# HGRN2 head: the level loop's scaled query and key factors get two buffers each, and the vector engine prepares the next level ahead of the current mask copy

A Trainium2 kernel in raw Bass, reviewed for correctness before it was run.

## The reference

~~~python
import jax, jax.numpy as jnp
from jax import lax
import numpy as np
D_MODEL = 1024
BATCH = 1
SEQ = 256
DEPTH = 2
DEC_BATCH = 8
DEC_SEQ = 8
PAST_LEN = 2048
PAGE_SIZE = 128
A_HEADS = 8
A_HEAD_DIM = 64
A_WIDTH = A_HEADS * A_HEAD_DIM
DECAY_LORA = 64
AAA_LORA = 64
GATE_LORA = 128
A_PROJ = 3 * A_WIDTH + DECAY_LORA + AAA_LORA + GATE_LORA
B_BLOCKS = 8
B_WIDTH = 512
B_BLOCK = B_WIDTH // B_BLOCKS
CONV_W = 4
LRU_C = 8.0
C_HEADS = 4
C_KDIM = 128
C_VDIM = 128
C_KWIDTH = C_HEADS * C_KDIM
C_WIDTH = C_HEADS * C_VDIM
CHUNK = 64
N_IN = A_PROJ + 2 * B_WIDTH + 2 * C_KWIDTH + 2 * C_WIDTH + 3 * D_MODEL
D_FF = 2816
RMS_EPS = 1e-6
GN_EPS = 64e-5
kernel_name = 'hybrid_rwkv7_rglru_hgrn2_decode_step'
def rmsnorm(x, g):
    xf = x.astype(jnp.float32)
    y = xf * lax.rsqrt(jnp.mean(xf * xf, axis=-1, keepdims=True) + RMS_EPS)
    return (y * g.astype(jnp.float32)).astype(x.dtype)
def swiglu(x, wg, wu, wd):
    return (jax.nn.silu(x @ wg) * (x @ wu)) @ wd
def rwkv7_mixer(p, shift_prev, s0, mu, w0, w2, a0, a2, g2, k_k, k_a, r_k, ln_g, ln_b):
    f32 = jnp.float32
    bsz, t_len, _ = p.shape
    prev = jnp.concatenate([shift_prev[:, None, :].astype(p.dtype), p[:, :-1]], axis=1)
    xs = p + mu * (prev - p)
    r, k, v, w1, a1, g1 = jnp.split(xs, [A_WIDTH, 2 * A_WIDTH, 3 * A_WIDTH, 3 * A_WIDTH + DECAY_LORA, 3 * A_WIDTH + DECAY_LORA + AAA_LORA], axis=-1)
    w = -jax.nn.softplus(-(w0 + jnp.tanh(w1) @ w2).astype(f32)) - 0.5
    decay = jnp.exp(-jnp.exp(w))
    a = jax.nn.sigmoid((a0 + a1 @ a2).astype(f32))
    g = (jax.nn.sigmoid(g1) @ g2).astype(f32)
    hs = (bsz, t_len, A_HEADS, A_HEAD_DIM)
    hp = (A_HEADS, A_HEAD_DIM)
    r = r.astype(f32).reshape(hs)
    k = k.astype(f32).reshape(hs)
    v = v.astype(f32).reshape(hs)
    decay = decay.reshape(hs)
    a = a.reshape(hs)
    kk = k * k_k.astype(f32).reshape(hp)
    kk = kk / jnp.maximum(jnp.sqrt(jnp.sum(kk * kk, axis=-1, keepdims=True)), 1e-12)
    k = k * (1.0 + (a - 1.0) * k_a.astype(f32).reshape(hp))
    def step(s, inp):
        r_t, w_t, k_t, v_t, kk_t, b_t = inp
        s_kk = jnp.einsum('bhvk,bhk->bhv', s, -kk_t)
        s = s * w_t[:, :, None, :] + s_kk[..., None] * b_t[:, :, None, :] + v_t[..., None] * k_t[:, :, None, :]
        return s, jnp.einsum('bhvk,bhk->bhv', s, r_t)
    xs_t = tuple(jnp.moveaxis(z, 1, 0) for z in (r, decay, k, v, kk, kk * a))
    s_last, y = lax.scan(step, s0.astype(f32), xs_t)
    y = jnp.moveaxis(y, 0, 1)
    mean = jnp.mean(y, axis=-1, keepdims=True)
    var = jnp.mean(jnp.square(y - mean), axis=-1, keepdims=True)
    y = (y - mean) * lax.rsqrt(var + GN_EPS) * ln_g.astype(f32).reshape(hp) + ln_b.astype(f32).reshape(hp)
    y = y + jnp.sum(r * k * r_k.astype(f32), axis=-1, keepdims=True) * v
    out = (y.reshape(bsz, t_len, A_WIDTH) * g).astype(p.dtype)
    return out, p[:, -1], s_last
def _lin_combine(earlier, later):
    a1, b1 = earlier
    a2, b2 = later
    return a1 * a2, a2 * b1 + b2
def rglru_mixer(p, conv_prev, h0, conv_w, conv_b, wa, ba, wx, bx, lam):
    f32 = jnp.float32
    bsz, t_len, _ = p.shape
    xb, gb = jnp.split(p, [B_WIDTH], axis=-1)
    xpad = jnp.concatenate([conv_prev.astype(p.dtype), xb], axis=1)
    xc = conv_b
    for j in range(CONV_W):
        xc = xc + xpad[:, j:j + t_len] * conv_w[j]
    xh = xc.reshape(bsz, t_len, B_BLOCKS, B_BLOCK)
    r = jax.nn.sigmoid((jnp.einsum('btgi,gij->btgj', xh, wa).reshape(bsz, t_len, B_WIDTH) + ba).astype(f32))
    i = jax.nn.sigmoid((jnp.einsum('btgi,gij->btgj', xh, wx).reshape(bsz, t_len, B_WIDTH) + bx).astype(f32))
    log_a = -LRU_C * r * jax.nn.softplus(-lam.astype(f32))
    a = jnp.exp(log_a)
    b = jnp.sqrt(-jnp.expm1(2.0 * log_a)) * i * xc.astype(f32)
    a_cum, b_cum = lax.associative_scan(_lin_combine, (a, b), axis=1)
    h = a_cum * h0.astype(f32)[:, None, :] + b_cum
    out = (h * jax.nn.gelu(gb.astype(f32))).astype(p.dtype)
    return out, xpad[:, t_len:], h[:, -1]
def hgrn2_mixer(p, s0, lb, norm_g):
    f32 = jnp.float32
    bsz, t_len, _ = p.shape
    q, fz, iv, gz = jnp.split(p, [C_KWIDTH, 2 * C_KWIDTH, 2 * C_KWIDTH + C_WIDTH], axis=-1)
    q = jax.nn.silu(q.astype(f32)).reshape(bsz, t_len, C_HEADS, C_KDIM)
    f = lb + (1.0 - lb) * jax.nn.sigmoid(fz.astype(f32))
    logf = jnp.log(f).reshape(bsz, t_len, C_HEADS, C_KDIM)
    k = (1.0 - f).reshape(bsz, t_len, C_HEADS, C_KDIM)
    v = iv.astype(f32).reshape(bsz, t_len, C_HEADS, C_VDIM)
    c = min(CHUNK, t_len)
    n_chunks = -(-t_len // c)
    pad = n_chunks * c - t_len
    def to_chunks(z):
        z = jnp.pad(z, ((0, 0), (0, pad), (0, 0), (0, 0)))
        return z.reshape(bsz, n_chunks, c, C_HEADS, -1).transpose(1, 0, 3, 2, 4)
    mask = jnp.tril(jnp.ones((c, c), dtype=bool))
    def step(s, inp):
        q_c, lf_c, k_c, v_c = inp
        g_cum = jnp.cumsum(lf_c, axis=2)
        o_inter = jnp.einsum('bhtk,bhkv->bhtv', q_c * jnp.exp(g_cum), s)
        diff = g_cum[:, :, :, None, :] - g_cum[:, :, None, :, :]
        dec = jnp.exp(jnp.where(mask[:, :, None], diff, -jnp.inf))
        att = jnp.einsum('bhtk,bhsk,bhtsk->bhts', q_c, k_c, dec)
        o = o_inter + jnp.einsum('bhts,bhsv->bhtv', att, v_c)
        g_last = g_cum[:, :, -1:, :]
        s = jnp.exp(g_last)[:, :, 0, :, None] * s + jnp.einsum('bhsk,bhsv->bhkv', k_c * jnp.exp(g_last - g_cum), v_c)
        return s, o
    s_last, o = lax.scan(step, s0.astype(f32), tuple(to_chunks(z) for z in (q, logf, k, v)))
    o = o.transpose(1, 0, 3, 2, 4).reshape(bsz, n_chunks * c, C_HEADS, C_VDIM)[:, :t_len]
    o = o * lax.rsqrt(jnp.mean(o * o, axis=-1, keepdims=True) + RMS_EPS) * norm_g.astype(f32).reshape(C_HEADS, C_VDIM)
    out = (o.reshape(bsz, t_len, C_WIDTH) * jax.nn.silu(gz.astype(f32))).astype(p.dtype)
    return out, s_last
def token_mix(u, l, P, lb_l, s_rwkv, s_shift, s_lru, s_conv, s_hgrn):
    proj = u @ P['w_in'][l]
    pa, pb, pc, pg = jnp.split(proj, [A_PROJ, A_PROJ + 2 * B_WIDTH, A_PROJ + 2 * B_WIDTH + 2 * C_KWIDTH + 2 * C_WIDTH], axis=-1)
    oa, n_shift, n_rwkv = rwkv7_mixer(pa, s_shift, s_rwkv, P['rwkv_mu'][l], P['rwkv_w0'][l], P['rwkv_w2'][l], P['rwkv_a0'][l], P['rwkv_a2'][l], P['rwkv_g2'][l], P['rwkv_k_k'][l], P['rwkv_k_a'][l], P['rwkv_r_k'][l], P['rwkv_ln_g'][l], P['rwkv_ln_b'][l])
    ob, n_conv, n_lru = rglru_mixer(pb, s_conv, s_lru, P['lru_conv_w'][l], P['lru_conv_b'][l], P['lru_wa'][l], P['lru_ba'][l], P['lru_wx'][l], P['lru_bx'][l], P['lru_lam'][l])
    oc, n_hgrn = hgrn2_mixer(pc, s_hgrn, lb_l, P['hgrn_norm_g'][l])
    ga, gb, gc = jnp.split(jax.nn.sigmoid(pg), 3, axis=-1)
    merged = ga * (oa @ P['proj_a'][l]) + gb * (ob @ P['proj_b'][l]) + gc * (oc @ P['proj_c'][l])
    return merged @ P['w_out'][l], (n_rwkv, n_shift, n_lru, n_conv, n_hgrn)
def run_trunk(x, s_rwkv, s_shift, s_lru, s_conv, s_hgrn, P, lb):
    collected = ([], [], [], [], [])
    for l in range(DEPTH):
        h = swiglu(rmsnorm(x, P['ffn1_pre_g'][l]), P['ffn1_wg'][l], P['ffn1_wu'][l], P['ffn1_wd'][l])
        x = x + 0.5 * rmsnorm(h, P['ffn1_post_g'][l])
        m, new = token_mix(rmsnorm(x, P['mix_pre_g'][l]), l, P, lb[l], s_rwkv[l], s_shift[l], s_lru[l], s_conv[l], s_hgrn[l])
        x = x + rmsnorm(m, P['mix_post_g'][l])
        h = swiglu(rmsnorm(x, P['ffn2_pre_g'][l]), P['ffn2_wg'][l], P['ffn2_wu'][l], P['ffn2_wd'][l])
        x = x + 0.5 * rmsnorm(h, P['ffn2_post_g'][l])
        for lst, t in zip(collected, new):
            lst.append(t)
    dt = s_rwkv.dtype
    return x, tuple(jnp.stack(lst, axis=0).astype(dt) for lst in collected)
def setup_inputs(seed: int = 0) -> dict:
    key = jax.random.key(seed)
    ks = iter(jax.random.split(key, 80))
    f32 = jnp.float32
    def nrm(shape, scale):
        return scale * jax.random.normal(next(ks), shape, f32)
    def gain(shape):
        return 1.0 + nrm(shape, 0.05)
    def unif(shape, lo, hi):
        return jax.random.uniform(next(ks), shape, f32, lo, hi)
    D, L = D_MODEL, DEPTH
    inp = {}
    inp['x_prompt'] = nrm((BATCH, SEQ, D), 1.0)
    inp['x_sample'] = nrm((DEC_BATCH, DEC_SEQ, D), 1.0)
    inp['state_rwkv'] = nrm((L, DEC_BATCH, A_HEADS, A_HEAD_DIM, A_HEAD_DIM), 0.1)
    inp['state_shift'] = nrm((L, DEC_BATCH, A_PROJ), 1.0)
    inp['state_lru'] = nrm((L, DEC_BATCH, B_WIDTH), 0.5)
    inp['state_conv'] = nrm((L, DEC_BATCH, CONV_W - 1, B_WIDTH), 1.0)
    inp['state_hgrn'] = nrm((L, DEC_BATCH, C_HEADS, C_KDIM, C_VDIM), 0.5)
    inp['ffn1_pre_g'] = gain((L, D))
    inp['ffn1_post_g'] = gain((L, D))
    inp['ffn1_wg'] = nrm((L, D, D_FF), D ** -0.5)
    inp['ffn1_wu'] = nrm((L, D, D_FF), D ** -0.5)
    inp['ffn1_wd'] = nrm((L, D_FF, D), D_FF ** -0.5)
    inp['mix_pre_g'] = gain((L, D))
    inp['mix_post_g'] = gain((L, D))
    inp['w_in'] = nrm((L, D, N_IN), D ** -0.5)
    inp['rwkv_mu'] = unif((L, A_PROJ), 0.0, 1.0)
    inp['rwkv_w0'] = nrm((L, A_WIDTH), 0.5)
    inp['rwkv_w2'] = nrm((L, DECAY_LORA, A_WIDTH), 0.1)
    inp['rwkv_a0'] = nrm((L, A_WIDTH), 0.1)
    inp['rwkv_a2'] = nrm((L, AAA_LORA, A_WIDTH), 0.1)
    inp['rwkv_g2'] = nrm((L, GATE_LORA, A_WIDTH), GATE_LORA ** -0.5)
    inp['rwkv_k_k'] = 0.85 + nrm((L, A_WIDTH), 0.05)
    inp['rwkv_k_a'] = gain((L, A_WIDTH))
    inp['rwkv_r_k'] = nrm((L, A_HEADS, A_HEAD_DIM), 0.1)
    inp['rwkv_ln_g'] = gain((L, A_WIDTH))
    inp['rwkv_ln_b'] = nrm((L, A_WIDTH), 0.02)
    inp['lru_conv_w'] = nrm((L, CONV_W, B_WIDTH), 0.5)
    inp['lru_conv_b'] = nrm((L, B_WIDTH), 0.02)
    inp['lru_wa'] = nrm((L, B_BLOCKS, B_BLOCK, B_BLOCK), B_BLOCK ** -0.5)
    inp['lru_ba'] = nrm((L, B_WIDTH), 0.02)
    inp['lru_wx'] = nrm((L, B_BLOCKS, B_BLOCK, B_BLOCK), B_BLOCK ** -0.5)
    inp['lru_bx'] = nrm((L, B_WIDTH), 0.02)
    inp['lru_lam'] = unif((L, B_WIDTH), 2.0, 6.0)
    inp['hgrn_lb_logits'] = nrm((L, C_KWIDTH), 1.0)
    inp['hgrn_norm_g'] = gain((L, C_WIDTH))
    inp['proj_a'] = nrm((L, A_WIDTH, D), A_WIDTH ** -0.5)
    inp['proj_b'] = nrm((L, B_WIDTH, D), B_WIDTH ** -0.5)
    inp['proj_c'] = nrm((L, C_WIDTH, D), C_WIDTH ** -0.5)
    inp['w_out'] = nrm((L, D, D), D ** -0.5)
    inp['ffn2_pre_g'] = gain((L, D))
    inp['ffn2_post_g'] = gain((L, D))
    inp['ffn2_wg'] = nrm((L, D, D_FF), D ** -0.5)
    inp['ffn2_wu'] = nrm((L, D, D_FF), D ** -0.5)
    inp['ffn2_wd'] = nrm((L, D_FF, D), D_FF ** -0.5)
    return inp
def reference(x_prompt, x_sample, state_rwkv, state_shift, state_lru, state_conv, state_hgrn,
              ffn1_pre_g, ffn1_post_g, ffn1_wg, ffn1_wu, ffn1_wd,
              mix_pre_g, mix_post_g, w_in,
              rwkv_mu, rwkv_w0, rwkv_w2, rwkv_a0, rwkv_a2, rwkv_g2, rwkv_k_k, rwkv_k_a, rwkv_r_k, rwkv_ln_g, rwkv_ln_b,
              lru_conv_w, lru_conv_b, lru_wa, lru_ba, lru_wx, lru_bx, lru_lam,
              hgrn_lb_logits, hgrn_norm_g,
              proj_a, proj_b, proj_c, w_out,
              ffn2_pre_g, ffn2_post_g, ffn2_wg, ffn2_wu, ffn2_wd):
    P = {
        'ffn1_pre_g': ffn1_pre_g, 'ffn1_post_g': ffn1_post_g, 'ffn1_wg': ffn1_wg, 'ffn1_wu': ffn1_wu, 'ffn1_wd': ffn1_wd,
        'mix_pre_g': mix_pre_g, 'mix_post_g': mix_post_g, 'w_in': w_in,
        'rwkv_mu': rwkv_mu, 'rwkv_w0': rwkv_w0, 'rwkv_w2': rwkv_w2, 'rwkv_a0': rwkv_a0, 'rwkv_a2': rwkv_a2,
        'rwkv_g2': rwkv_g2, 'rwkv_k_k': rwkv_k_k, 'rwkv_k_a': rwkv_k_a, 'rwkv_r_k': rwkv_r_k,
        'rwkv_ln_g': rwkv_ln_g, 'rwkv_ln_b': rwkv_ln_b,
        'lru_conv_w': lru_conv_w, 'lru_conv_b': lru_conv_b, 'lru_wa': lru_wa, 'lru_ba': lru_ba,
        'lru_wx': lru_wx, 'lru_bx': lru_bx, 'lru_lam': lru_lam,
        'hgrn_norm_g': hgrn_norm_g,
        'proj_a': proj_a, 'proj_b': proj_b, 'proj_c': proj_c, 'w_out': w_out,
        'ffn2_pre_g': ffn2_pre_g, 'ffn2_post_g': ffn2_post_g, 'ffn2_wg': ffn2_wg, 'ffn2_wu': ffn2_wu, 'ffn2_wd': ffn2_wd,
    }
    lb_cum = jnp.cumsum(jax.nn.softmax(hgrn_lb_logits.astype(jnp.float32), axis=0), axis=0)
    lb = lb_cum - lb_cum[0]
    bp = x_prompt.shape[0]
    dt = state_rwkv.dtype
    y_prompt, p_st = run_trunk(
        x_prompt,
        jnp.zeros((DEPTH, bp, A_HEADS, A_HEAD_DIM, A_HEAD_DIM), dt),
        jnp.zeros((DEPTH, bp, A_PROJ), dt),
        jnp.zeros((DEPTH, bp, B_WIDTH), dt),
        jnp.zeros((DEPTH, bp, CONV_W - 1, B_WIDTH), dt),
        jnp.zeros((DEPTH, bp, C_HEADS, C_KDIM, C_VDIM), dt),
        P, lb)
    y_sample, s_st = run_trunk(x_sample, state_rwkv, state_shift, state_lru, state_conv, state_hgrn, P, lb)
    return (y_prompt, y_sample, p_st[0], p_st[1], p_st[2], p_st[3], p_st[4], s_st[0], s_st[1], s_st[2], s_st[3], s_st[4])
_drawn_inputs = setup_inputs
def setup_inputs(seed=0):
    import zlib
    import numpy as np
    out = dict(_drawn_inputs(seed))
    spreads = {}
    factors = {'rwkv_k_k': 4.31, 'lru_ba': 8.0, 'lru_bx': 7.509}
    for name, (base, spread) in spreads.items():
        noise = np.random.default_rng([zlib.crc32(name.encode()), seed]).standard_normal(out[name].shape)
        drawn = base * np.exp(spread * noise) if base else spread * noise
        out[name] = __import__('jax').numpy.asarray(drawn.astype(out[name].dtype))
    for name, factor in factors.items():
        out[name] = (out[name] * factor).astype(out[name].dtype)
    return out
~~~

## The kernel before

This version passed the check below.

Parts that the change does not touch are left out, as marked.

~~~python
from contextlib import ExitStack
import numpy as np
import concourse.bass as bass
from concourse import mybir
F32 = mybir.dt.float32
F32R = mybir.dt.float32r
U32 = mybir.dt.uint32
ALU = mybir.AluOpType
ACT = mybir.ActivationFunctionType
AX = mybir.AxisListType
P = 128
D = 1024
KD = D // P
L = 2
TP = 256
NB = 8
TS = 8
T = TP + NB * TS
DFF = 2816
KF = DFF // P
CH = 64
NCH = T // CH
HP = 4
BLK = 2048
EPS = 1e-6
GN_EPS = 64e-5
EM05 = float(np.exp(-0.5))
B_F1, B_A, B_B, B_C, B_G0, B_G1, B_PROJ, B_OUT, B_F2, NBLK = 0, 34, 42, 46, 54, 58, 66, 72, 76, 110
NFF = 2 * (B_A - B_F1)
Q_F1, Q_A, Q_B, Q_C, Q_G0, Q_G1, Q_PROJ, Q_OUT, Q_F2, NPAIR = 0, 26, 34, 38, 46, 50, 58, 70, 74, 100
PARAMS = [("ffn1_pre_g", 8), ("ffn1_post_g", 8), ("mix_pre_g", 8), ("mix_post_g", 8), ("ffn2_pre_g", 8),
# ... lines 32 to 34 left out
PCOL = {}
# ... lines 36 to 39 left out
NPARAM = _n
def constants():
    i = np.arange(P)
    s, t = i[:, None], i[None, :]
    head = (s // CH) == (t // CH)
    batch = (s // TS) == (t // TS)
    parts = {
        "ident": s == t,
        "ones": np.ones((P, P)),
        "blk": head,
# ... lines 50 to 52 left out
        "level": np.concatenate([((s // (2 * h)) == (t // (2 * h))) & (s % (2 * h) < h) & (t % (2 * h) >= h)
                                 for h in (1, 2, 4, 8, 16, 32, 64)], 1),
        "mask_b": ((s % CH) // TS) == np.arange(NB)[None, :],
    }
    tok = np.arange(T)
    seg_a = np.where(tok < TP, tok % CH != 0, tok % TS != 0)
    seg_b = np.where(tok < TP, tok != 0, tok % TS != 0)
    parts["seg_a"] = np.broadcast_to(seg_a, (P, T))
    parts["seg_b"] = np.broadcast_to(seg_b, (P, T))
# ... lines 62 to 66 left out
CONST_AT = constants()[1]
NCONST = sum(w for _, w in CONST_AT.values())
def trunk(nc, xT, wstream, smallw, params, logits, consts, st_shift, st_rwkv, st_lru, st_conv, st_hgrn,
          yT, o_shift, o_rwkv, o_lru, o_conv, o_hgrn):
    ctx = ExitStack()
    with ctx:
        def sb(name, *shape):
            return ctx.enter_context(nc.sbuf_tensor(name, [P, *shape], F32))
        def shared(name, *shape, views=()):
            with ExitStack() as before:
                split = [before.enter_context(nc.sbuf_tensor(n, [P, *s], F32R)) for n, s in views]
            return sb(name, *shape), *split
        def sem(name):
            return ctx.enter_context(nc.semaphore(name))
        cst = sb("cst", NCONST)
        def const(name, *shape):
            a, w = CONST_AT[name]
            v = cst[:, a:a + w]
            return v.rearrange("p (a b) -> p a b", a=shape[0]) if shape else v
        ident, ones, blk, istack = const("ident"), const("ones"), const("blk"), const("istack")
        mask_p, mask_s, level = const("mask_p"), const("mask_s"), const("level", 7)
        mask_b, seg_a, seg_b = const("mask_b"), const("seg_a"), const("seg_b")
# ... lines 89 to 102 left out
        E = sb("E", 5, NCH, P)
        YE = sb("YE", NCH, P)
        epst = sb("epst", 2)
        tmp, *wlo = shared("tmp", 13 * T, views=[("wlo0", (BLK,)), ("wlo1", (BLK,))])
        pair = tmp[:, 0:6 * T].rearrange("p (a t) -> p a t", a=6)
        zs, btok, ktok = (tmp[:, i * T:(i + 2) * T].rearrange("p (c s) -> p c s", c=NCH) for i in (6, 8, 10))
        vtok = tmp[:, 12 * T:13 * T].rearrange("p (c s) -> p c s", c=NCH)
        st = sb("st", NCH, CH)
# ... lines 111 to 117 left out
        ssn = sb("ssn", NB, CH)
        hs = sb("hs", NB, P)
        hsn = sb("hsn", NB, P)
        shift_in = sb("shift_in", 14, NB)
        shift_out = sb("shift_out", 14, NB + 1)
        lru_in = sb("lru_in", 4, NB)
        lru_out = sb("lru_out", 4, NB + 1)
        conv_in = sb("conv_in", 4, NB, 3)
        conv_out = sb("conv_out", 4, NB + 1, 3)
        spc = sb("spc", 6, 4)
        ov, hfh, hfl, *whi = shared("ov", 64, T, views=[("hfh", (KF, T)), ("hfl", (KF, T)), ("whi0", (BLK,)), ("whi1", (BLK,))])
        gs, h32 = ov[:, 60:62, :], ov[:, 62:64, :]
        gate, pbc, oa, lo = ov[:, 0:24, :], ov[:, 24:48, :], ov[:, 48:52, :], ov[:, 52:64, :]
        ob, oc = pbc[:, 0:4, :], pbc[:, 8:12, :]
        pa = gate[:, 0:14, :]
        logd, cum, cumm, kk0, kp, bb, gam, igam, gamm = (gate[:, 14 + i, :] for i in range(9))
        xs, dd = pair[:, 0:3, :], pair[:, 3:6, :]
        kksq, rkr, nrm = (dd[:, i, :] for i in range(3))
        sqf = sq[:, :, :].rearrange("p a t -> p (a t)")
        hof = ho[:, :, :].rearrange("p a t -> p (a t)")
        def chunks(v):
            return v.rearrange("p (c s) -> p c s", c=NCH)
        abq = sqf.rearrange("p (c k s) -> p c k s", c=NCH, k=4)
        ao = [chunks(hof[:, 640 * i:640 * (i + 1)]) for i in range(2)]
        tinv, tinvt = chunks(hof[:, 1280:1920]), chunks(hof[:, 1920:2560])
        y_, ysq = (zs[:, :, :].rearrange("p c s -> p (c s)")[:, i * T:(i + 1) * T] for i in range(2))
        dev, sd = (ktok[:, :, :].rearrange("p c s -> p (c s)")[:, i * T:(i + 1) * T] for i in range(2))
        rsd = btok[:, :, :].rearrange("p c s -> p (c s)")[:, 0:T]
        def streams(v):
            return v.rearrange("p (b v) -> p b v", b=NB)
        ub = streams(zs[:, :, :].rearrange("p c s -> p (c s)")[:, 0:512])
        vb, tmpb = streams(hof[:, 0:512]), streams(hof[:, 640:1152])
        hq, hf, hk = xs[:, 0, :], xs[:, 1, :], xs[:, 2, :]
        pre, suf, gzs = dd[:, 0, :], dd[:, 1, :], dd[:, 2, :]
        qp, ks, att, sgq, sgf, sgz, osb, osq = (ho[:, i, :] for i in range(8))
        vt3 = sqf[:, 0:384].rearrange("p (c v) -> p c v", c=3)
        kt3 = sqf[:, 384:768].rearrange("p (c v) -> p c v", c=3)
        hvb = streams(sqf[:, 768:1792])
        hst = sqf[:, 1792:2048].rearrange("p (b v) -> p b v", b=2)
        hv = ktok[:, :, :].rearrange("p c s -> p (c s)")[:, 0:T]
        hrt = zs[:, :, :].rearrange("p c s -> p (c s)")[:, 0:T]
        hrs = btok[:, :, :].rearrange("p c s -> p (c s)")[:, 0:T]
        XPW = 3 + TP + NB * (3 + TS)
        xp = pair[:, :, :].rearrange("p a t -> p (a t)")[:, 0:4 * XPW].rearrange("p (k n) -> p k n", k=4)
        xc, lr, li, la = sq[:, 0:4, :], sq[:, 4:8, :], ho[:, 0:4, :], ho[:, 4:8, :]
        lth, lb_, lge = lo[:, 0:4, :], lo[:, 4:8, :], lo[:, 8:12, :]
        merged = pbc[:, 12:20, :]
        dps = ctx.enter_context(nc.psum_tensor("dps", [P, 4, 512], F32))
        mx = ctx.enter_context(nc.psum_tensor("mx", [P, 4, 512], F32))
        mx01 = mx[:, 0:2, :].rearrange("p b n -> p (b n)")
        mx23 = mx[:, 2:4, :].rearrange("p b n -> p (b n)")
        names = """const_loaded lg_loaded x_loaded prm_loaded prm_ready sw_loaded shift_loaded lru_loaded ss_loaded hs_loaded
        block_done proj_half x_new sq_ready hi_ready lo_ready uf_ready uh_ready sum_done rt_ready u_ready silu_ready h_ready
        lgexp_in lgexp_out zero_ready eps_ready pa_ready pbc_ready lora_in_ready lora_act_ready lora_done lora_ready
        kk0_ready kksq_ready kn_done norm_ready rkr_ready rk_done cum_ready cumm_ready gam_ready ve_ready
        e_ready abq_done abq_ready tok_done tok_ready ao_ready z_done z_ready pt_done t_ready
        p_done pn_ready u_done uc_ready s_done s_ready y_done ye_ready sp_done spn_ready sr_done sy_done su_done
        suc_ready sst_done ye4_ready yt_done yt_ready mean_done dev_ready devsq_ready var_done sd_ready oa_ready
        ss_stored ssn_ready shift_stored shift_out_ready
        xc_ready lg_done lgate_ready spln_ready lam_ready a_ready b2_ready bs_ready ob_ready
        lru_out_ready lru_stored
        hsig_ready hq_ready att_done qk_ready ht_done ht_ready hkt_ready hst1_done hst1_ready
        hb_ready hst_done o_done osq_ready om_done osd_ready oc_ready hs_stored hsn_ready
        merged_ready y_stored shift_free lru_free ss_free hs_free""".split()
        S = {n: sem(n) for n in names}
        w_loaded = [sem("w_loaded0"), sem("w_loaded1")]
        pair_free = [sem("pair_free0"), sem("pair_free1")]
        def pcol(name, i, n=1):
            a = PCOL[name]
            return prm[:, a + i:a + i + n] if isinstance(i, int) else prm[:, bass.ds(i + a, n)]
        def tiles_at(t, i, n):
            return t[:, i:i + n, :] if isinstance(i, int) else t[:, bass.ds(i, n), :]
        def tile_at(t, i):
            return t[:, i, :] if isinstance(i, int) else t[:, bass.ds(i, 1), :].rearrange("p a t -> p (a t)")
        def wait_block(eng, l, j):
            eng.wait_ge(S["block_done"], l * NBLK + (j + 3))
# ... lines 194 to 222 left out
        def _(pool):
# ... lines 224 to 229 left out
            with pool.Fori(0, L) as l:
# ... lines 231 to 263 left out
                with pool.Fori(0, 4) as p:
                    n = l * 4 + p
                    wait_apart(pool, "oc_ready", n + 1)
                    pool.dma_start(hs[:, :, :], st_hgrn[bass.ds(n, 1)].rearrange("a p b v -> (a p) b v"))\
                        .then_inc(S["hs_loaded"], 16)
                    wait_apart(pool, "hsn_ready", n + 1)
                    pool.dma_start(o_hgrn[bass.ds(n, 1), :, 0:1, :].rearrange("a p b v -> (a p) (b v)"), hst[:, 1, :])\
                        .then_inc(S["hs_stored"], 16)
                    pool.dma_start(o_hgrn[bass.ds(n, 1), :, 1:NB + 1, :].rearrange("a p b v -> (a p) b v"),
# ... lines 273 to 280 left out
        def _(pe):
# ... lines 282 to 306 left out
            def dense(l, b, q, turns, n_in=None):
                with pe.Fori(0, turns) as i:
                    for s in range(2):
                        block_in(l, i + b // 2, s)
                        pair_wait(l, i + q // 2, s)
                        tiles(s, KD, 256, u, s, fresh=None if n_in is None or s else (l, n_in))\
                            .then_inc(S["block_done"], 1)
            def split_tiles(s, kt, hi, lo_, half, first=True, last=True, k0=0, fresh=None):
# ... lines 315 to 324 left out
            def ffn(l, b, q, f):
# ... lines 326 to 328 left out
                with pe.Fori(0, KF // 2) as i:
                    for s in range(2):
                        split_in(i, s)
                        pair_wait(l, i + q // 2, s)
                        split_tiles(s, KD, uh[:, :, :], ul[:, :, :], s, fresh=None if s else (l, 2 * f))\
                            .then_inc(S["block_done"], 1)
                for j in range(12):
                    half, part = j // 3, j % 3
                    pe.wait_ge(S["lo_ready"], l * NFF + (B_A * f + KF + j + 3))
                    if part == 0:
                        pair_wait(l, (q + KF + half) // 2, half % 2)
                    pe.wait_ge(S["h_ready"], l * 22 + (11 * f + 1 + (4, 8, 11)[part]))
                    split_tiles(j % 2, 8 if part < 2 else 6, hfh, hfl, half % 2, first=part == 0, last=part == 2,
                                k0=8 * part).then_inc(S["block_done"], 1)
                    if j in (4, 7, 10):
                        norm_sum(l, 4 * f + 1, (j // 3 - 1,))
# ... lines 345 to 351 left out
            def attention(l, p, chunks_):
                n = l * HP + p
                for c in chunks_:
                    if c >= 2:
                        pe.wait_ge(S["abq_ready"], n * 5 + (c - 1))
                    pe.matmul(mx[:, c % 2, 0:256], E[:, 2, c, :], E[:, 0:2, c, :], start=True, stop=True,
                              skip_group_check=True)
                    pe.matmul(mx[:, c % 2, 256:512], E[:, 3, c, :], E[:, 0:2, c, :], start=False, stop=True,
                              skip_group_check=True).then_inc(S["abq_done"], 1)
            def rwkv_pair(l, p, more):
# ... lines 362 to 371 left out
                for c in range(NCH):
                    m = pe.transpose(mx23[:, c * P:(c + 1) * P], E[:, 2, c, :], ident)
                m.then_inc(S["tok_done"], 1)
                pe.wait_ge(S["abq_ready"], n * 5 + 5)
                for c in range(NCH):
                    m = pe.transpose(mx01[:, c * P:(c + 1) * P], E[:, 3, c, :], ident)
                m.then_inc(S["tok_done"], 1)
                pe.wait_ge(S["ve_ready"], n + 1)
# ... lines 380 to 385 left out
                for c in range(NCH):
                    m = pe.transpose(mx01[:, c * P:(c + 1) * P], ao[0][:, c, :], ident)
                m.then_inc(S["z_done"], 1)
                filler(0)
                pe.wait_ge(S["tok_ready"], n * 3 + 3)
                for li in range(1, 6):
                    nch = NCH if li <= 2 else NCH - 1
                    nt = NCH if li < 2 else NCH - 1 if li < 5 else 0
                    pe.wait_ge(S["ao_ready"], n * 6 + (li + 1))
                    pe.wait_ge(S["t_ready"], n * 6 + li)
# ... lines 396 to 404 left out
                    for c in range(nt):
                        pe.matmul(mx23[:, c * P:(c + 1) * P], tinvt[:, c, :], zs[:, c, :], start=True, stop=True)
                    for c in range(nch):
                        m = pe.matmul(mx01[:, c * P:(c + 1) * P], zs[:, c, :], tinvt[:, c, :], start=True, stop=True)
                    m.then_inc(S["pt_done"], 1)
                pe.wait_ge(S["t_ready"], n * 6 + 6)
                aE, rE = E[:, 0, :, :], E[:, 1, :, :]
                for c in range(NCH - 1):
                    pe.matmul(mx[:, 0, 0:CH], abq[:, c, 2, :], vtok[:, c, :], start=True, stop=c == 0)\
                        .then_inc(S["p_done"], 1) if c == 0 else \
                        pe.matmul(mx[:, 0, 0:CH], abq[:, c, 2, :], vtok[:, c, :], start=True, stop=False)
                    if c > 0:
                        pe.wait_ge(S["s_ready"], n * 4 + c)
                        pe.matmul(mx[:, 0, 0:CH], aE[:, c, :], st[:, c, :], start=False, stop=True)\
                            .then_inc(S["p_done"], 1)
                    pe.wait_ge(S["pn_ready"], n * 4 + (c + 1))
                    pe.matmul(mx[:, 1, 0:CH], tinvt[:, c, :], pn[:, :], start=True, stop=True).then_inc(S["u_done"], 1)
                    pe.wait_ge(S["uc_ready"], n * 4 + (c + 1))
                    pe.matmul(mx[:, 3, 0:CH], btok[:, c, :], uu[:, :], start=True, stop=False)
                    pe.matmul(mx[:, 3, 0:CH], ktok[:, c, :], vtok[:, c, :], start=False, stop=True)\
                        .then_inc(S["s_done"], 1)
                    yc = mx[:, 2, c * CH:(c + 1) * CH]
                    if c > 0:
                        pe.matmul(yc, rE[:, c, :], st[:, c, :], start=True, stop=False)
                    pe.matmul(yc, abq[:, c, 1, :], uu[:, :], start=c == 0, stop=False)
                    m = pe.matmul(yc, abq[:, c, 3, :], vtok[:, c, :], start=False, stop=True)
                m.then_inc(S["y_done"], 1)
                c = NCH - 1
# ... lines 433 to 441 left out
                pe.wait_ge(S["suc_ready"], n + 1)
                pe.matmul(mx[:, 3, 0:CH], abq[:, c, 1, :], uu[:, :], start=True, stop=False)
                pe.matmul(mx[:, 3, 0:CH], abq[:, c, 3, :], vtok[:, c, :], start=False, stop=True)\
                    .then_inc(S["sy_done"], 1)
                pe.matmul(mx[:, 0, :], btok[:, c, :], ub.rearrange("p b v -> p (b v)"), start=True, stop=False)
                pe.matmul(mx[:, 0, :], ktok[:, c, :], vb.rearrange("p b v -> p (b v)"), start=False, stop=True)\
                    .then_inc(S["sst_done"], 1)
                pe.wait_ge(S["ye4_ready"], n + 1)
# ... lines 450 to 457 left out
                    attention(l, p + 1, (0, 1))
                pe.wait_ge(S["devsq_ready"], n + 1)
                pe.matmul(mx[:, 3, 0:T], blk, ysq, start=True, stop=True).then_inc(S["var_done"], 1)
                filler(2)
                if more:
                    attention(l, p + 1, (2, 3))
                filler(3)
                if more:
                    attention(l, p + 1, (4,))
            def hgrn_head(l, p):
                n = l * 4 + p
                SPAN = [(0, P), (P, 2 * P), (2 * P, T)]
                def filler(f):
                    s, c = f // 2, f % 2
                    if c == 0:
                        block_in(l, p + B_G1 // 2, s)
                        pair_wait(l, p + Q_G1 // 2, s)
                    m = tiles(s, KD, 256, u, s, cols=(c,))
                    if c == 1:
                        m.then_inc(S["block_done"], 1)
                pe.wait_ge(S["oc_ready"], n + 1)
                pe.wait_ge(S["hsig_ready"], n + 1)
                for c, (a, b) in enumerate(SPAN):
                    m = pe.transpose(mx[0:b - a, 2, c * P:(c + 1) * P], hv[:, a:b], ident)
                m.then_inc(S["ht_done"], 1)
                filler(0)
                pe.wait_ge(S["hq_ready"], n + 1)
                for a, b in SPAN:
                    m = pe.matmul(mx[0:b - a, 0, a:b], hk[:, a:b], hq[:, a:b], start=True, stop=True)
                m.then_inc(S["att_done"], 1)
                for li in range(7):
                    pe.wait_ge(S["qk_ready"], n * 7 + (li + 1))
                    for a, b in SPAN if li < 3 else SPAN[:2]:
                        m = pe.matmul(mx[0:b - a, (li + 1) % 2, a:b], ks[:, a:b], qp[:, a:b], start=True, stop=True)
                    m.then_inc(S["att_done"], 1)
                pe.wait_ge(S["hkt_ready"], n + 1)
                for c, (a, b) in enumerate(SPAN):
                    m = pe.transpose(mx[0:b - a, 3, c * P:(c + 1) * P], ks[:, a:b], ident)
                m.then_inc(S["ht_done"], 1)
                filler(1)
                pe.wait_ge(S["ht_ready"], n * 2 + 2)
                pe.matmul(mx[:, 2, 0:P], kt3[:, 0, :], vt3[:, 0, :], start=True, stop=True)
                pe.matmul(mx[:, 2, P:2 * P], kt3[:, 1, :], vt3[:, 1, :], start=True, stop=True)\
                    .then_inc(S["hst1_done"], 1)
                pe.wait_ge(S["hb_ready"], n + 1)
                for j in range(2):
                    m = pe.matmul(mx[:, j, :], kt3[0:CH, 2, :], hvb[0:CH, 4 * j:4 * j + 4, :], start=True, stop=True)
                m.then_inc(S["hst_done"], 1)
                pe.wait_ge(S["hst1_ready"], n + 1)
                pe.wait_ge(S["hs_loaded"], n * 16 + 16)
                pe.matmul(mx[:, 3, 0:P], vt3[:, 0, :], att[:, 0:P], start=True, stop=True)
                pe.matmul(mx[:, 3, P:2 * P], vt3[:, 1, :], att[:, P:2 * P], start=True, stop=False)
                pe.matmul(mx[:, 3, P:2 * P], hst[:, 0, :], qp[:, P:2 * P], start=False, stop=True)
                pe.matmul(mx[:, 3, 2 * P:T], vt3[0:CH, 2, :], att[0:CH, 2 * P:T], start=True, stop=False)
                for b in range(NB):
                    t0 = TP + b * TS
                    m = pe.matmul(mx[:, 3, t0:t0 + TS], hs[:, b, :], qp[:, t0:t0 + TS], start=False, stop=b == NB - 1)
                m.then_inc(S["o_done"], 1)
                pe.wait_ge(S["osq_ready"], n + 1)
                pe.matmul(mx[:, 2, 0:T], ones, osq, start=True, stop=True).then_inc(S["om_done"], 1)
                filler(2)
                filler(3)
            with pe.Fori(0, L) as l:
                ffn(l, B_F1, Q_F1, 0)
                norm_sum(l, 2)
                dense(l, B_A, Q_A, 3, n_in=1)
                for s in range(2):
                    block_in(l, B_A // 2 + 3, s)
                    pair_wait(l, Q_A // 2 + 3, s)
                    tiles(s, KD, P, u, s, cols=(0,)).then_inc(S["block_done"], 1)
                dense(l, B_B, Q_B, 1)
                pe.wait_ge(S["sw_loaded"], l * 16 + 16)
                pe.wait_ge(S["lora_act_ready"], l + 1)
                for kind in range(3):
                    if kind:
                        pe.wait_ge(S["lora_ready"], l * 3 + kind)
                    a, b, which = ((0, CH, 0), (CH, P, 0), (0, P, 1))[kind]
                    src = kp if kind == 2 else bb
                    for j in range(4):
                        m = pe.matmul(mx[:, j, 0:T], sw[a:b, which, j * P:(j + 1) * P], src[a:b, :], start=True, stop=True)
                    m.then_inc(S["lora_done"], 1)
                dense(l, B_B + 2, Q_B + 2, 1)
                key_sums(l, 0)
                pe.wait_ge(S["e_ready"], l * HP + 1)
                attention(l, 0, range(NCH))
                with pe.Fori(0, HP - 1) as p:
                    rwkv_pair(l, p, True)
                rwkv_pair(l, HP - 1, False)
                dense(l, B_G0, Q_G0, 1)
                pe.wait_ge(S["xc_ready"], l + 1)
# ... lines 548 to 558 left out
                for br, src in enumerate((oa, ob, oc)):
                    for s in range(2):
                        block_in(l, B_PROJ // 2 + br, s)
                        for half in range(2):
                            pair_wait(l, (Q_PROJ + 4 * br + 2 * s) // 2, half)
                            m = tiles(s, 4, 512, src, half, col0=2 * half)
                            m.then_inc(S["block_done"] if half else S["proj_half"], 1)
                wait_apart(pe, "merged_ready", l + 1)
                for j in range(4):
# ... lines 568 to 575 left out
        def _(act):
# ... lines 577 to 638 left out
            def rwkv_pair(l, p, more):
# ... lines 640 to 642 left out
                act.wait_ge(S["tok_done"], n * 3 + 2)
                fn(ktok[:, :, :], chunks(mx01[:, 0:640]), ACT.Copy).then_inc(S["tok_ready"], 1)
                act.wait_ge(S["tok_done"], n * 3 + 3)
                fn(vtok[:, :, :], chunks(mx[:, 2, 0:T]), ACT.Copy).then_inc(S["tok_ready"], 1)
                for li in range(1, 6):
                    nch = NCH if li <= 2 else NCH - 1
                    act.wait_ge(S["z_done"], n * 6 + (li + 1))
                    fn(zs[:, 0:nch, :], mx01[:, 0:nch * P].rearrange("p (c s) -> p c s", c=nch), ACT.Copy)\
                        .then_inc(S["z_ready"], 1)
                    if li == 2:
# ... lines 653 to 760 left out
        def _(dve):
# ... lines 762 to 799 left out
            fence()
            def norm_in(l, idx, gname, split=False):
                dve.wait_ge(S["rt_ready"], l * 6 + (idx + 1))
                nc.vector.reciprocal(rs[:, :], rt[:, :])
# ... lines 804 to 808 left out
                for j in range(4):
                    for k in (2 * j, 2 * j + 1):
                        m = stt(u[:, k, :], x[:, k, :], pcol(gname, k), rs[:, :], ALU.mult, ALU.mult)
                    m.then_inc(S["uf_ready" if split else "u_ready"], 1)
                    if split and j:
                        low(j - 1)
# ... lines 815 to 918 left out
            def rwkv_pair(l, p, more):
# ... lines 920 to 954 left out
                for c in range(NCH - 1):
# ... lines 956 to 964 left out
                    if c:
                        stt(st[:, c + 1, :], mx[:, 3, 0:CH], g, stg[:, :], ALU.mult, ALU.add)\
                            .then_inc(S["s_ready"], 1)
                    else:
                        ts(st[:, 1, :], mx[:, 3, 0:CH], g, ALU.mult).then_inc(S["s_ready"], 1)
                    fence()
                    if more:
                        if c == 0:
                            dve.wait_ge(S["gam_ready"], n + 2)
                        half(2 + c // 2, c % 2, bb if c < 2 else kp, igam)
                dve.wait_ge(S["y_done"], n + 1)
                for h in range(2):
# ... lines 977 to 1031 left out
            def rglru(l):
# ... lines 1033 to 1038 left out
                for k in range(4):
                    nc.vector.tensor_copy(xps[:, k, :, 0:3], conv_in[:, k, :, :])
                    nc.vector.tensor_copy(xps[:, k, :, 3:3 + TS],
                                          pbc[:, k, TP:T].rearrange("p (b n) -> p b n", b=NB))
                fence()
                for j in range(4):
                    for k in range(4):
                        w = pcol("lru_conv_w", 4 * j + k)
                        for dst, src in ((xc[:, k, 0:TP], xp[:, k, j:j + TP]), (xcs[:, k, :, :], xps[:, k, :, j:j + TS])):
                            if j == 0:
                                m = ts(dst, src, w, ALU.mult, pcol("lru_conv_b", k), ALU.add)
                            else:
                                m = stt(dst, src, w, dst, ALU.mult, ALU.add)
                    if j < 3:
# ... lines 1053 to 1056 left out
                for k in range(4):
                    nc.vector.tensor_copy(conv_out[:, k, 1:NB + 1, :], xps[:, k, :, TS:TS + 3])
                dve.wait_ge(S["lgate_ready"], l * 2 + 2)
                mul(li, li, xc)
# ... lines 1061 to 1071 left out
                fence()
                tt(lbs, lbs, h0, ALU.add)
                fence()
                for k in range(4):
                    nc.vector.tensor_tensor_scan(lr[:, k, :], la[:, k, :], lb_[:, k, :], 0.0, ALU.mult, ALU.add)
                fence()
                nc.vector.tensor_copy(lru_out[:, :, 0:1], lr[:, :, TP - 1:TP])
                nc.vector.tensor_copy(lru_out[:, :, 1:NB + 1],
                                      lr[:, :, TP:T].rearrange("p k (b n) -> p k b n", b=NB)[:, :, :, TS - 1])\
                    .then_inc(S["lru_out_ready"], 1)
                mul(ob, lr, lge).then_inc(S["ob_ready"], 1)
                nc.vector.tensor_copy(lbc[:, 1, :], tile_at(lbt, l))
                fence()
                ts(lbc[:, 0, :], lbc[:, 1, :], -1.0, ALU.mult, 1.0, ALU.add)
                fence()
            def hgrn_head(l, p):
                n = l * 4 + p
                dve.wait_ge(S["hsig_ready"], n + 1)
                mul(hq, sgq, tile_at(pbc, p + 8))
                ts(hf, sgf, lbc[:, 0, :][:, bass.ds(p, 1)], ALU.mult, lbc[:, 1, :][:, bass.ds(p, 1)], ALU.add)
                mul(gzs, sgz, tile_at(pbc, p + 20))
                nc.vector.memset(suf, 1.0)
                nc.vector.memset(att, 0.0)
                fence()
                nc.vector.tensor_copy(pre, hf)
                ts(hk, hf, -1.0, ALU.mult, 1.0, ALU.add).then_inc(S["hq_ready"], 1)
                def keep(mask, bank, small=True):
                    mask = mask.bitcast(U32)
                    nc.vector.copy_predicated(att[:, 0:TP].rearrange("p (c t) -> p c t", c=2),
                                              mask.unsqueeze(1).to_broadcast([P, 2, P]),
                                              mx[:, bank, 0:TP].rearrange("p (c t) -> p c t", c=2))
                    if small:
                        nc.vector.copy_predicated(att[0:CH, TP:T], mask[0:CH, 0:CH], mx[0:CH, bank, TP:T])
                for li in range(7):
                    h = 1 << li
                    e = T if li < 3 else TP
                    def part(v, which):
                        return v[:, 0:e].rearrange("p (n w) -> p n w", w=2 * h)[:, :, which * h:which * h + h]
                    def edge(v, which):
                        last = v[:, 0:e].rearrange("p (n w) -> p n w", w=2 * h)[:, :, which * h + h - 1:which * h + h]
                        return last.to_broadcast([P, e // (2 * h), h])
                    fence()
                    mul(part(qp, 1), part(hq, 1), part(pre, 1))
                    mul(part(ks, 0), part(hk, 0), part(suf, 0)).then_inc(S["qk_ready"], 1)
                    mul(part(suf, 0), part(suf, 0), edge(pre, 1))
                    fence()
                    mul(part(pre, 1), part(pre, 1), edge(pre, 0))
                    if li == 0:
                        wait_apart(dve, "att_done", n * 8 + 1)
                        keep(ident, 0)
                        fence()
                    wait_apart(dve, "att_done", n * 8 + (li + 2))
                    keep(level[:, li, :], (li + 1) % 2, li < 3)
                fence()
                mul(ks, hk, suf).then_inc(S["hkt_ready"], 1)
                mul(qp, hq, pre)
                dve.wait_ge(S["hs_free"], n + 1)
                dve.wait_ge(S["ht_ready"], n * 2 + 1)
                mul(hvb[0:CH, :, :], vt3[0:CH, 2, :].unsqueeze(1).to_broadcast([CH, NB, P]),
                    mask_b[0:CH, :].unsqueeze(2).to_broadcast([CH, NB, P])).then_inc(S["hb_ready"], 1)
                glast = pre[:, TP:T].rearrange("p (b t) -> p b t", b=NB)[:, :, TS - 1:TS]
                dve.wait_ge(S["hs_loaded"], n * 16 + 16)
                mul(hsn[:, :, :], hs[:, :, :], glast.to_broadcast([P, NB, P]))
                dve.wait_ge(S["hst1_done"], n + 1)
                nc.vector.tensor_copy(hst[:, 0, :], mx[:, 2, 0:P])
                fence()
                stt(hst[:, 1, :], hst[:, 0, :], pre[:, TP - 1:TP], mx[:, 2, P:2 * P], ALU.mult, ALU.add)\
                    .then_inc(S["hst1_ready"], 1)
                dve.wait_ge(S["hst_done"], n + 1)
                tt(hsn[:, :, :], hsn[:, :, :], streams(mx01), ALU.add).then_inc(S["hsn_ready"], 1)
                dve.wait_ge(S["osd_ready"], n + 1)
                nc.vector.reciprocal(hrs, hrt)
                fence()
                mul(osb, osb, hrs)
                fence()
                stt(tile_at(oc, p), osb, pcol("hgrn_norm_g", p), gzs, ALU.mult, ALU.mult).then_inc(S["oc_ready"], 1)
                fence()
            with dve.Fori(0, L) as l:
                nc.vector.tensor_copy(prm[:, :], tile_at(prm_all, l)).then_inc(S["prm_ready"], 1)
                ffn(l, B_F1, 0)
                norm_in(l, 2, "mix_pre_g")
                ts(spc[:, 3, :], pcol("lru_lam", 0, 4), -1.0, ALU.mult, 0.0, ALU.max)
                fence()
                dve.wait_ge(S["spln_ready"], l + 1)
                tt(spc[:, 3, :], spc[:, 3, :], spc[:, 2, :], ALU.add)
                fence()
                ts(spc[:, 4, :], spc[:, 3, :], -8.0, ALU.mult)
                ts(spc[:, 5, :], spc[:, 3, :], 8.0, ALU.mult).then_inc(S["lam_ready"], 1)
                dve.wait_ge(S["pa_ready"], l + 1)
# ... lines 1161 to 1164 left out
                nc.vector.tensor_copy(shift_out[:, :, 1:NB + 1],
                                      pa[:, :, TP:T].rearrange("p k (b n) -> p k b n", b=NB)[:, :, :, TS - 1])\
                    .then_inc(S["shift_out_ready"], 1)
                wait_apart(dve, "lora_ready", l * 3 + 3)
# ... lines 1169 to 1176 left out
                with dve.Fori(0, HP - 1) as p:
                    rwkv_pair(l, p, True)
                rwkv_pair(l, HP - 1, False)
                rglru(l)
                with dve.Fori(0, 4) as p:
                    hgrn_head(l, p)
                dve.wait_ge(S["hs_free"], l * 4 + 5)
                for br in range(3):
                    for s in range(2):
                        for half in range(2):
                            if half:
                                wait_block(dve, l, B_PROJ + 2 * br + s)
                            else:
                                dve.wait_ge(S["proj_half"], l * 6 + (2 * br + s + 1))
                            k = 4 * s + 2 * half
                            dst = merged[:, k:k + 2, :] if br == 0 else xs[:, 0:2, :]
                            mul(dst, dps[:, 2 * half:2 * half + 2, 0:T], gate[:, 8 * br + k:8 * br + k + 2, :])\
                                .then_inc(pair_free[half], 1)
# ... lines 1195 to 1204 left out
def weight_blocks(w, k_parts, width, l):
    w = w[l].reshape(w.shape[1] // P, P, w.shape[2])
    out = []
    for c in range(0, w.shape[2], width):
        k = 0
        for kt in k_parts:
            part = np.moveaxis(w[k:k + kt, :, c:c + width], 0, 1).reshape(P, -1)
            blk = np.zeros((P, BLK), np.float32)
            blk[:, :part.shape[1]] = part
            out.append(blk)
            k += kt
    return out
def kernel(**inputs):
    import concourse.bacc as _bacc
    from concourse.bass_utils import run_bass_kernel_spmd as _run
    I = {k: np.asarray(v) for k, v in inputs.items()}
    blocks = []
    for l in range(L):
        for f in ("ffn1", "ffn2"):
            g, u_ = (weight_blocks(I[f"{f}_w{c}"], [KD], 256, l) for c in "gu")
            ff = [b for two in zip(g, u_) for b in two] + weight_blocks(I[f"{f}_wd"], [8, 8, 6], 256, l)
            if f == "ffn1":
# ... lines 1227 to 1233 left out
                blocks += weight_blocks(I["w_out"], [KD], 256, l)
            else:
                blocks += ff
    arrays = {"wstream": np.stack(blocks)}
# ... lines 1238 to 1256 left out
    outs = {"yT": (P, KD, T), "o_shift": (L, P, 14, NB + 1), "o_rwkv": (L * HP, P, NB + 1, 64),
            "o_lru": (L, P, 4, NB + 1), "o_conv": (L, P, 4, (NB + 1) * 3), "o_hgrn": (L * 4, P, NB + 1, P)}
    nc = _bacc.Bacc("TRN2", target_bir_lowering=False, num_devices=1)
    arrays = {k: np.ascontiguousarray(v) for k, v in arrays.items()}
    args = {k: nc.dram_tensor(f"in_{k}", v.shape, F32, kind="ExternalInput").ap() for k, v in arrays.items()}
    args.update({k: nc.dram_tensor(f"out_{k}", s, F32, kind="ExternalOutput").ap() for k, s in outs.items()})
# ... lines 1263 to 1272 left out
    c = np.ascontiguousarray
    return (c(y[:TP].reshape(1, TP, D)), c(y[TP:].reshape(NB, TS, D)),
            *(c(a[:, :1]) for a in (rwkv, shift, lru, conv, hgrn)),
            *(c(a[:, 1:]) for a in (rwkv, shift, lru, conv, hgrn)))
~~~

## The change

The seven-level intra-chunk attention of each HGRN2 head made the vector engine and the tensor engine take turns: factors, matmul, masked copy, then the next factors. The change gives `qp` and `ks` a second buffer in halves of `zs` and `ktok` that the head does not otherwise use. The factors of level `li + 1` are then computed while the tensor engine multiplies level `li`. The final full-width `hk * suf` and `hq * pre` also move ahead of the last masked copy, so the key transposes can start sooner.

~~~diff
--- before.py
+++ after.py
@@ -149,8 +149,10 @@
         vb, tmpb = streams(hof[:, 0:512]), streams(hof[:, 640:1152])
         hq, hf, hk = xs[:, 0, :], xs[:, 1, :], xs[:, 2, :]
         pre, suf, gzs = dd[:, 0, :], dd[:, 1, :], dd[:, 2, :]
         qp, ks, att, sgq, sgf, sgz, osb, osq = (ho[:, i, :] for i in range(8))
+        qps = qp, zs[:, :, :].rearrange("p c s -> p (c s)")[:, T:2 * T]
+        kss = ks, ktok[:, :, :].rearrange("p c s -> p (c s)")[:, T:2 * T]
         vt3 = sqf[:, 0:384].rearrange("p (c v) -> p c v", c=3)
         kt3 = sqf[:, 384:768].rearrange("p (c v) -> p c v", c=3)
         hvb = streams(sqf[:, 768:1792])
         hst = sqf[:, 1792:2048].rearrange("p (b v) -> p b v", b=2)
@@ -487,13 +489,13 @@
                 m.then_inc(S["att_done"], 1)
                 for li in range(7):
                     pe.wait_ge(S["qk_ready"], n * 7 + (li + 1))
                     for a, b in SPAN if li < 3 else SPAN[:2]:
-                        m = pe.matmul(mx[0:b - a, (li + 1) % 2, a:b], ks[:, a:b], qp[:, a:b], start=True, stop=True)
+                        m = pe.matmul(mx[0:b - a, (li + 1) % 2, a:b], kss[li % 2][:, a:b], qps[li % 2][:, a:b], start=True, stop=True)
                     m.then_inc(S["att_done"], 1)
                 pe.wait_ge(S["hkt_ready"], n + 1)
                 for c, (a, b) in enumerate(SPAN):
-                    m = pe.transpose(mx[0:b - a, 3, c * P:(c + 1) * P], ks[:, a:b], ident)
+                    m = pe.transpose(mx[0:b - a, 3, c * P:(c + 1) * P], kss[1][:, a:b], ident)
                 m.then_inc(S["ht_done"], 1)
                 filler(1)
                 pe.wait_ge(S["ht_ready"], n * 2 + 2)
                 pe.matmul(mx[:, 2, 0:P], kt3[:, 0, :], vt3[:, 0, :], start=True, stop=True)
@@ -506,13 +508,13 @@
                 pe.wait_ge(S["hst1_ready"], n + 1)
                 pe.wait_ge(S["hs_loaded"], n * 16 + 16)
                 pe.matmul(mx[:, 3, 0:P], vt3[:, 0, :], att[:, 0:P], start=True, stop=True)
                 pe.matmul(mx[:, 3, P:2 * P], vt3[:, 1, :], att[:, P:2 * P], start=True, stop=False)
-                pe.matmul(mx[:, 3, P:2 * P], hst[:, 0, :], qp[:, P:2 * P], start=False, stop=True)
+                pe.matmul(mx[:, 3, P:2 * P], hst[:, 0, :], qps[1][:, P:2 * P], start=False, stop=True)
                 pe.matmul(mx[:, 3, 2 * P:T], vt3[0:CH, 2, :], att[0:CH, 2 * P:T], start=True, stop=False)
                 for b in range(NB):
                     t0 = TP + b * TS
-                    m = pe.matmul(mx[:, 3, t0:t0 + TS], hs[:, b, :], qp[:, t0:t0 + TS], start=False, stop=b == NB - 1)
+                    m = pe.matmul(mx[:, 3, t0:t0 + TS], hs[:, b, :], qps[1][:, t0:t0 + TS], start=False, stop=b == NB - 1)
                 m.then_inc(S["o_done"], 1)
                 pe.wait_ge(S["osq_ready"], n + 1)
                 pe.matmul(mx[:, 2, 0:T], ones, osq, start=True, stop=True).then_inc(S["om_done"], 1)
                 filler(2)
@@ -1101,31 +1103,35 @@
                                               mask.unsqueeze(1).to_broadcast([P, 2, P]),
                                               mx[:, bank, 0:TP].rearrange("p (c t) -> p c t", c=2))
                     if small:
                         nc.vector.copy_predicated(att[0:CH, TP:T], mask[0:CH, 0:CH], mx[0:CH, bank, TP:T])
-                for li in range(7):
+                def factors(li):
                     h = 1 << li
                     e = T if li < 3 else TP
                     def part(v, which):
                         return v[:, 0:e].rearrange("p (n w) -> p n w", w=2 * h)[:, :, which * h:which * h + h]
                     def edge(v, which):
                         last = v[:, 0:e].rearrange("p (n w) -> p n w", w=2 * h)[:, :, which * h + h - 1:which * h + h]
                         return last.to_broadcast([P, e // (2 * h), h])
                     fence()
-                    mul(part(qp, 1), part(hq, 1), part(pre, 1))
-                    mul(part(ks, 0), part(hk, 0), part(suf, 0)).then_inc(S["qk_ready"], 1)
+                    mul(part(qps[li % 2], 1), part(hq, 1), part(pre, 1))
+                    mul(part(kss[li % 2], 0), part(hk, 0), part(suf, 0)).then_inc(S["qk_ready"], 1)
                     mul(part(suf, 0), part(suf, 0), edge(pre, 1))
                     fence()
                     mul(part(pre, 1), part(pre, 1), edge(pre, 0))
-                    if li == 0:
-                        wait_apart(dve, "att_done", n * 8 + 1)
-                        keep(ident, 0)
+                factors(0)
+                wait_apart(dve, "att_done", n * 8 + 1)
+                keep(ident, 0)
+                for li in range(7):
+                    if li < 6:
+                        factors(li + 1)
+                    else:
                         fence()
+                        mul(kss[1], hk, suf).then_inc(S["hkt_ready"], 1)
+                        mul(qps[1], hq, pre)
                     wait_apart(dve, "att_done", n * 8 + (li + 2))
                     keep(level[:, li, :], (li + 1) % 2, li < 3)
                 fence()
-                mul(ks, hk, suf).then_inc(S["hkt_ready"], 1)
-                mul(qp, hq, pre)
                 dve.wait_ge(S["hs_free"], n + 1)
                 dve.wait_ge(S["ht_ready"], n * 2 + 1)
                 mul(hvb[0:CH, :, :], vt3[0:CH, 2, :].unsqueeze(1).to_broadcast([CH, NB, P]),
                     mask_b[0:CH, :].unsqueeze(2).to_broadcast([CH, NB, P])).then_inc(S["hb_ready"], 1)
~~~

## The check

The check is the build for the chip, then a run in the instruction-level simulator with its race detector on. The run must end, and the outputs must be finite and agree with the reference within bounds. The ways it can end:

A. it passes
B. a data race: two accesses to the same memory (SBUF, PSUM or DRAM) that nothing orders, a PSUM bank conflict among them
C. a semaphore race: a wait that different increments can meet, or an increment or clear that is not ordered with a wait and can change what the wait sees
D. deadlock or hang: instructions wait on each other for ever, whether the build finds the cycle, the simulator stops, or the run times out
E. NaN or inf turns up in an output or on the way
F. wrong values: finite, but they differ from the reference by more than the check allows
G. a read of memory that was never written or still holds another tile's data, or an access out of bounds
H. the build refuses the kernel: no space, an operand or instruction that the hardware rules do not allow, or a check of the builder such as low-precision accumulation
I. the chip stops the program with an error

## The review, before the run

**Factor buffers within a head.** DVE writes `qps[li % 2]` and `kss[li % 2]`, and PE reads them after `qk_ready >= n*7 + li + 1`.
- Trip `li` calls `factors(li + 1)`, which overwrites the buffers that level `li - 1` read.
- Trip `li - 1` has already waited for `att_done >= n*8 + li + 1`, which is exactly level `li - 1`'s increment.
- At `li = 0`, `factors(1)` writes pair 1, which no level of this head has read yet.
- At `li = 6`, `mul(kss[1], hk, suf)` overwrites level 5's buffer. Its `att_done` of `n*8 + 7` was awaited in trip 5, and level 6 reads pair 0.

**Counts.** `qk_ready` gets 7 per head: one from `factors(0)` and six from trips 0 to 5. `att_done` gets 8: the ident matmul plus seven levels. DVE waits for 1 through 8. `hkt_ready` is still incremented once per head. DVE publishes at most one level ahead and each PE wait is met by an earlier DVE instruction, so no cycle appears. DVE alone increments `qk_ready` and `hkt_ready`, and PE alone increments `att_done`. As each of these semaphores is raised by one engine's compute instructions alone, overshooting a `wait_ge` on it does no harm.

**PSUM banks.** Level `li` uses bank `(li + 1) % 2`.
- During `keep(level[li])`, PE may be writing level `li + 1` into bank `li % 2`, which is the other bank.
- The previous reader of bank `li % 2` is `keep(level[li-1])`, or `keep(ident, 0)` for level 1. Both precede the `fence()` that opens `factors(li + 1)`, so they precede its `qk_ready`.
- The earlier `hkt_ready` lets the transposes into bank 3 and the `kt3` products into bank 2 overlap `keep(level[6])`, which reads bank 1.
- The state matmuls into banks 0 and 1 still wait for `hb_ready`, which comes after that copy and a fence.

**Final values.** `hkt_ready` covers `kss[1]` only. `qps[1]` is written just after it. PE first reads it after `hst1_ready`, which DVE increments later in program order with fences between. All PE consumers visible (the transposes, the `hst` product, the eight `hs` products) now name index 1, the buffer that is written.

**New storage.** `zs` and `ktok` hold 5·128 = 640 = 2·T columns, so `[T:2*T]` fits exactly. The head uses only the first halves: `hrt` in `zs` and `hv` in `ktok`. `pair` ends at 6T, and the new slices are tmp 7T–8T and 11T–12T.
- The latest earlier occupants are `ysq` and `sd`. PE's read of `ysq` precedes `var_done`, then `sd_ready`, then DVE's reciprocal, so DVE is ordered after both.
- Between heads, `o_done` leads through `osq_ready`, `om_done` and `osd_ready` to DVE before it rewrites pair 1.
- Later, `wlo1` (tmp 2048–4096) covers both slices. Its high counterpart aliases `oa`, which the projections read, and `wlo0` aliases the projection scratch `xs`. The split therefore has to follow the projections, which follow the last head's reads in PE order.

**Uninitialised or stale columns.** Each level fills half of the columns that its matmuls read from each factor buffer. The new slices hold finite RWKV data at first. Each product element depends on one key column and one query column. `copy_predicated` takes only masked pairs, whose columns were freshly written, so stale columns never reach `att`.

**DVE hazards.** `factors` starts with a fence and has another before the in-place `pre` update. The `li = 6` branch starts with a fence, so `pre` and `suf` are complete for the final products. `keep` calls are separated by fences, and one fence follows the last.

**Shapes and names.** The tuples have two entries, and `li` is a Python integer on both engines. 320 divides by 2, 4 and 8, and 256 by the larger widths. The arithmetic is unchanged.

**Least trusted place.** The aliases of `zs[T:2T]` and `ktok[T:2T]` deserve the least trust, because the ACT side of the head is not shown. Every named view there uses first halves only, which closes the suspicion as far as the text allows.

Chances: A 88%, B 5%, C 1%, D 1%, E 1%, F 2%, G 1%, H 1%, I 0%.

Forecast: A

## The result

The version passed the check.

## Which parts matter

Each of these was run through the same check:

- the change without its part at lines 491 to 495 (from `m = pe.matmul(mx[0:b - a, (li + 1) % 2, a:b], ks[:, a:b], qp[:, a:b], `) of the kernel before: failed with a data race ("RaceCondition: Single-core race (core 0) / WRITE(ho) without proper synchronization with prior op READ(ho) which is PE instruction #2566, but this WRITE is only synchronized with PE instructions through #2565. / Prior Instruction I-2131 :  PE Matmult wait:S[qk_ready]>=R[PE_tmp_2128] out=[dt.float32@mx_set:[[2048, 128], [1, 128]]] in=[dt.float32@ho_set:[[2560, 128], [1, 128]], dt.float32@ho_set+320:[[2560, 128], [1, 128]]] start_tensor_calc=True stop_tensor_calc=True tile_size=(128, 128) tile_position=(0, 0) ")
- the change without its part at lines 510 to 510 (from `pe.matmul(mx[:, 3, P:2 * P], hst[:, 0, :], qp[:, P:2 * P], start=False`) of the kernel before: gave wrong values ("output 0 (1, 256, 1024): relative error 1.034e-01 (under 2e-2 is asked for); farthest at (0, 132, 529): -3.4816083908081055 for -0.1340579390525818 / output 1 (8, 8, 1024): relative error 5.425e-06 (under 2e-2 is asked for); farthest at (5, 0, 760): 1.566995620727539 for 1.5670733451843262 / output 2 (2, 1, 8, 64, 64): relative error 1.380e-05 (under 2e-2 is asked for); farthest at (1, 0, 2, 43, 52): 0.13174858689308167 for 0.13218823075294495")

## Why

The change needs at least three things: no factor buffer is rewritten before its matmul has finished, every consumer names the buffer that holds its data, and no PSUM bank is overwritten while its copy is pending. One run bears on each of the first two. The full version passed with the race detector on.

**Level factors.** `factors(li)` writes `qps[li % 2]` and `kss[li % 2]`. PE reads the same index after `pe.wait_ge(S["qk_ready"], n * 7 + (li + 1))`. Trip `li` of the DVE loop calls `factors(li + 1)`, which reuses the buffers of level `li - 1`. Trip `li - 1` has already passed `wait_apart(dve, "att_done", n * 8 + (li + 1))`, and that count is level `li - 1`'s own increment, since the `ident` product takes the first. So one level runs ahead, and the level still in flight always uses the other index.

The run without lines 491 to 495 shows why PE must alternate. That part holds both the level matmuls and the key transposes, and without it those instructions read plain `qp` and `ks`, which are index 0. The detector reported a `WRITE(ho)` against a PE `READ(ho)` that is "only synchronized with PE instructions through #2565", the reading instruction being #2566. The instruction printed waits on `qk_ready`, reads `ho_set` and `ho_set+320`, and writes the start of `mx_set`. That is bank 0, so `(li + 1) % 2` is 0 and the level is odd. There the DVE is preparing an even level into index 0 and has awaited only the level before. Which trip it was is not printed.

**Final factors.** `mul(kss[1], hk, suf)` at `li = 6` overwrites level 5's buffer. Trip 5 awaited `n*8 + 7`, level 5's increment, and level 6 uses index 0. `hkt_ready` covers only `kss[1]`. `qps[1]` is written next, and PE reads it after `pe.wait_ge(S["hst1_ready"], n + 1)`, which the DVE increments later in its program.

The run without line 510 shows the naming slip: the `hst[:, 0, :]` product read `qp` again. No race was reported first. Output 0 had relative error 1.034e-01, while output 1 stayed at 5.425e-06. Line 510 writes columns `P:2 * P`, prompt tokens 128 to 255, and the sample tokens go through the `hs` products, which this run leaves on index 1. The worst element is token 132. Of the even levels, only level 2 takes offset 4 as a query column, so index 0 holds `hq` times the product inside one block of four. The right factor multiplies from token 128. Intermediate values were not printed, so this last step is a reading of the code.

**Banks.** `keep(level[li], (li + 1) % 2, ...)` reads one bank while PE may fill the other with level `li + 1`. The earlier reader of that other bank is `keep` of level `li - 1`, or `keep(ident, 0)` for level 1. It stands before the `fence()` that opens `factors(li + 1)`, hence before its `qk_ready`. Moving `keep(ident, 0)` after `factors(1)` would let level 1 write bank 0 during that copy (not run).

**Stale columns.** Each level writes half of the columns that its matmuls read from each buffer. The `level` masks keep only key columns of the first half and query columns of the second, which are the freshly written ones.

**Not settled.** The new slices of `zs` and `ktok` were not tested apart, nor was the earlier `hkt_ready`, the transposes' index alone or the `hs` products' index alone (not run). The bodies of `fence` and `wait_apart` are not printed.

## On a chip

The run shows no speed, so whether the overlap saves time on a chip is open; nothing shown measures it. PE writes and VectorE reads of PSUM can now overlap more, and the Trainium skill page "PSUM — Partial Sum Buffer" says that two engines meeting in one bank and quadrant raise an error and spoil data instead of stalling. The bank parity and the waits in the code keep each level copy apart from the level matmuls, but no chip run is shown.

## The review in hindsight

The forecast was right. Two steps decided it, and both runs bear them out.

The first is the buffer count: "Trip `li - 1` has already waited for `att_done >= n*8 + li + 1`, which is exactly level `li - 1`'s increment." That margin is one level. The run without lines 491 to 495 loses it by leaving PE on index 0, and the detector reports the overwrite.

The second is the consumer list: "All PE consumers visible (the transposes, the `hst` product, the eight `hs` products) now name index 1, the buffer that is written." The run without line 510 breaks one entry of that list and gives wrong prompt values with no race reported first.

The place named as least trusted, the second halves of `zs` and `ktok`, caused no trouble in the full run, but no run isolates it. The ordering there rests partly on ACT lines that are left out, which the review said.

No real flaw affects the result. The review worked through the index rule and the wait margin without saying that their slips can fail differently: in these runs the short margin was reported by the race detector, while the wrong index on a settled buffer was caught by the output comparison.

## What to carry to other kernels

When a buffer is split in two so that a producer can run ahead, check two separate things: that the wait before each rewrite covers the last reader of that same index, and that every consumer, including those after the loop, names the index that its own data was written to. The first slip was reported as a race here. The second read a buffer that was ordered but wrong, and only the comparison with the reference showed it. Check the PSUM bank parity as well, since the producer running ahead also lets the matmuls run ahead of the copies.
